# Low-part subtraction of the four activation sums in the seven-product blocks moved from the Vector engine to GpSimd, with TensorE's waits on it renumbered

A Trainium2 kernel in raw Bass, reviewed for correctness before it was run.

## The reference

~~~python
import jax, jax.numpy as jnp
from jax import lax
import numpy as np
D_MODEL = 1024
BATCH = 1
SEQ = 2048
DEPTH = 1
DEC_BATCH = 1
DEC_SEQ = 64
PAST_LEN = 1024
CHUNK = 64
N_BRANCH = 4
W_BR = D_MODEL // 2
GMLP_CHUNK = 128
GMLP_HEADS = 4
GMLP_HD = W_BR // GMLP_HEADS
CONV_K = 31
POOL_WINDOWS = (2, 4, 8, 16)
POOL_GROUPS = len(POOL_WINDOWS)
POOL_GD = W_BR // POOL_GROUPS
POOL_STATE = max(POOL_WINDOWS) - 1
SHORT_K = 3
N_PARTS = 12
N_IN = N_PARTS * W_BR + N_BRANCH * D_MODEL
SPLITS = tuple(W_BR * i for i in range(1, N_PARTS + 1))
EPS = 1e-6
kernel_name = 'hybrid_gated_branch_streaming_step'
def rmsnorm(x, g):
    xf = x.astype(jnp.float32)
    r = lax.rsqrt(jnp.mean(xf * xf, axis=-1, keepdims=True) + EPS)
    return (xf * r).astype(x.dtype) * g
def layernorm(x, g, b):
    xf = x.astype(jnp.float32)
    mu = jnp.mean(xf, axis=-1, keepdims=True)
    var = jnp.mean(jnp.square(xf - mu), axis=-1, keepdims=True)
    return ((xf - mu) * lax.rsqrt(var + EPS)).astype(x.dtype) * g + b
def causal_depthwise(ext, w):
    c = ext.shape[-1]
    return lax.conv_general_dilated(ext, w[:, None, :].astype(ext.dtype), window_strides=(1,),
                                    padding='VALID', dimension_numbers=('NWC', 'WIO', 'NWC'),
                                    feature_group_count=c)
def gmlp_spatial(u, v, w_s, b_s):
    bsz, t, _ = v.shape
    ln = min(t, GMLP_CHUNK)
    n = t // ln
    mask = jnp.tril(jnp.ones((ln, ln), v.dtype))
    w = w_s[:, :ln, :ln] * mask
    vc = v.reshape(bsz, n, ln, GMLP_HEADS, GMLP_HD)
    mixed = jnp.einsum('hts,bnshc->bnthc', w, vc) + b_s[:, :ln].T[None, None, :, :, None]
    return u * mixed.reshape(bsz, t, W_BR)
def multiscale_pool(ext, start_pos, pool_w, pool_scale):
    bsz = ext.shape[0]
    t = ext.shape[1] - POOL_STATE
    xf = ext.astype(jnp.float32)
    cs = jnp.concatenate([jnp.zeros_like(xf[:, :1]), jnp.cumsum(xf, axis=1)], axis=1)
    pos = start_pos + jnp.arange(t)
    x_tok = xf[:, POOL_STATE:]
    outs = []
    for g, w in enumerate(POOL_WINDOWS):
        sl = slice(g * POOL_GD, (g + 1) * POOL_GD)
        hi = cs[:, POOL_STATE + 1:, sl]
        lo = cs[:, POOL_STATE + 1 - w:POOL_STATE + 1 - w + t, sl]
        cnt = jnp.minimum(pos + 1, w).astype(jnp.float32)[None, :, None]
        outs.append((hi - lo) / cnt - x_tok[:, :, sl])
    p = jnp.stack(outs, axis=2).astype(ext.dtype)
    p = jnp.einsum('btgc,gcd->btgd', p, pool_w).reshape(bsz, t, W_BR)
    return p * pool_scale
def trunk(x, conv_states, pool_states, short_states, start_pos, g_pre, g_post, w_in, b_gate,
          ln_v_g, ln_v_b, w_s, b_s, conv_b_w, conv_b_bias, ln_b_g, ln_b_b, pool_w, pool_scale,
          conv_d_w, w_branch, w_out):
    bsz, t, _ = x.shape
    new_conv, new_pool, new_short, v_rows = [], [], [], []
    for l in range(DEPTH):
        h = rmsnorm(x, g_pre[l])
        proj = h @ w_in[l]
        (a_u, a_v, a_z, b_a, b_b, b_z, c_x, c_z, d_b, d_c, d_x, d_z,
         gate_logits) = jnp.split(proj, SPLITS, axis=-1)
        v_n = layernorm(a_v, ln_v_g[l], ln_v_b[l])
        out_a = gmlp_spatial(a_u, v_n, w_s[l], b_s[l]) * jax.nn.silu(a_z)
        glu = b_a * jax.nn.sigmoid(b_b)
        ext_b = jnp.concatenate([conv_states[l], glu], axis=1)
        cb = causal_depthwise(ext_b, conv_b_w[l]) + conv_b_bias[l]
        out_b = jax.nn.silu(layernorm(cb, ln_b_g[l], ln_b_b[l])) * jax.nn.silu(b_z)
        ext_c = jnp.concatenate([pool_states[l], c_x], axis=1)
        out_c = multiscale_pool(ext_c, start_pos, pool_w[l], pool_scale[l]) * jax.nn.silu(c_z)
        ext_d = jnp.concatenate([short_states[l], d_c * d_x], axis=1)
        out_d = d_b * causal_depthwise(ext_d, conv_d_w[l]) * jax.nn.silu(d_z)
        gates = jax.nn.sigmoid(gate_logits + b_gate[l]).reshape(bsz, t, N_BRANCH, D_MODEL)
        merged = gates[:, :, 0] * (out_a @ w_branch[l, 0])
        merged = merged + gates[:, :, 1] * (out_b @ w_branch[l, 1])
        merged = merged + gates[:, :, 2] * (out_c @ w_branch[l, 2])
        merged = merged + gates[:, :, 3] * (out_d @ w_branch[l, 3])
        y = merged @ w_out[l]
        x = x + rmsnorm(y, g_post[l])
        new_conv.append(ext_b[:, -(CONV_K - 1):])
        new_pool.append(ext_c[:, -POOL_STATE:])
        new_short.append(ext_d[:, -(SHORT_K - 1):])
        v_rows.append(v_n)
    return x, jnp.stack(new_conv), jnp.stack(new_pool), jnp.stack(new_short), jnp.stack(v_rows)
def setup_inputs(seed: int = 0) -> dict:
    key = jax.random.key(seed)
    ks = jax.random.split(key, 22)
    n = jax.random.normal
    f32 = jnp.float32
    return {
        'x_prompt': n(ks[0], (BATCH, SEQ, D_MODEL), f32),
        'x_sample': n(ks[1], (DEC_BATCH, DEC_SEQ, D_MODEL), f32),
        'state_conformer_conv': 0.5 * n(ks[2], (DEPTH, DEC_BATCH, CONV_K - 1, W_BR), f32),
        'state_pool': n(ks[3], (DEPTH, DEC_BATCH, POOL_STATE, W_BR), f32),
        'state_short_conv': 0.5 * n(ks[4], (DEPTH, DEC_BATCH, SHORT_K - 1, W_BR), f32),
        'g_pre': 1.0 + 0.05 * n(ks[5], (DEPTH, D_MODEL), f32),
        'g_post': 1.0 + 0.05 * n(ks[6], (DEPTH, D_MODEL), f32),
        'w_in': n(ks[7], (DEPTH, D_MODEL, N_IN), f32) * D_MODEL ** -0.5,
        'b_gate': 0.02 * n(ks[8], (DEPTH, N_BRANCH * D_MODEL), f32),
        'ln_v_g': 1.0 + 0.05 * n(ks[9], (DEPTH, W_BR), f32),
        'ln_v_b': 0.02 * n(ks[10], (DEPTH, W_BR), f32),
        'w_s': n(ks[11], (DEPTH, GMLP_HEADS, GMLP_CHUNK, GMLP_CHUNK), f32) * GMLP_CHUNK ** -0.5,
        'b_s': 1.0 + 0.1 * n(ks[12], (DEPTH, GMLP_HEADS, GMLP_CHUNK), f32),
        'conv_b_w': n(ks[13], (DEPTH, CONV_K, W_BR), f32) * CONV_K ** -0.5,
        'conv_b_bias': 0.02 * n(ks[14], (DEPTH, W_BR), f32),
        'ln_b_g': 1.0 + 0.05 * n(ks[15], (DEPTH, W_BR), f32),
        'ln_b_b': 0.02 * n(ks[16], (DEPTH, W_BR), f32),
        'pool_w': n(ks[17], (DEPTH, POOL_GROUPS, POOL_GD, POOL_GD), f32) * POOL_GD ** -0.5,
        'pool_scale': 1.0 + 0.1 * n(ks[18], (DEPTH, W_BR), f32),
        'conv_d_w': n(ks[19], (DEPTH, SHORT_K, W_BR), f32) * SHORT_K ** -0.5,
        'w_branch': n(ks[20], (DEPTH, N_BRANCH, W_BR, D_MODEL), f32) * W_BR ** -0.5,
        'w_out': n(ks[21], (DEPTH, D_MODEL, D_MODEL), f32) * D_MODEL ** -0.5,
    }
def reference(x_prompt, x_sample, state_conformer_conv, state_pool, state_short_conv, g_pre, g_post,
              w_in, b_gate, ln_v_g, ln_v_b, w_s, b_s, conv_b_w, conv_b_bias, ln_b_g, ln_b_b,
              pool_w, pool_scale, conv_d_w, w_branch, w_out):
    assert x_sample.shape[1] <= CHUNK
    weights = (g_pre, g_post, w_in, b_gate, ln_v_g, ln_v_b, w_s, b_s, conv_b_w, conv_b_bias,
               ln_b_g, ln_b_b, pool_w, pool_scale, conv_d_w, w_branch, w_out)
    bp = x_prompt.shape[0]
    dt = x_prompt.dtype
    zc = jnp.zeros((DEPTH, bp, CONV_K - 1, W_BR), dt)
    zp = jnp.zeros((DEPTH, bp, POOL_STATE, W_BR), dt)
    zs = jnp.zeros((DEPTH, bp, SHORT_K - 1, W_BR), dt)
    y_prompt, conv_p, pool_p, short_p, _ = trunk(x_prompt, zc, zp, zs, 0, *weights)
    y_sample, conv_s, pool_s, short_s, v_s = trunk(x_sample, state_conformer_conv, state_pool,
                                                   state_short_conv, PAST_LEN, *weights)
    return (y_prompt, y_sample, conv_p, pool_p, short_p, conv_s, pool_s, short_s, v_s)
_drawn_inputs = setup_inputs
def setup_inputs(seed=0):
    import zlib
    import numpy as np
    out = dict(_drawn_inputs(seed))
    spreads = {}
    factors = {'state_short_conv': 8.768,
     'b_gate': 8.0,
     'ln_v_b': 2.725,
     'conv_b_bias': 6.788,
     'ln_b_g': 3.954,
     'ln_b_b': 23.286,
     'state_pool': 3.302,
     'pool_scale': 3.015,
     'b_s': 3.374}
    for name, (base, spread) in spreads.items():
        noise = np.random.default_rng([zlib.crc32(name.encode()), seed]).standard_normal(out[name].shape)
        drawn = base * np.exp(spread * noise) if base else spread * noise
        out[name] = __import__('jax').numpy.asarray(drawn.astype(out[name].dtype))
    for name, factor in factors.items():
        out[name] = (out[name] * factor).astype(out[name].dtype)
    return out
~~~

## The kernel before

This version passed the check below.

Parts that the change does not touch are left out, as marked.

~~~python
import concourse.bass as bass
from concourse import mybir
F32 = mybir.dt.float32
F32R = mybir.dt.float32r
ALU = mybir.AluOpType
ACT = mybir.ActivationFunctionType
P = 128
DM = 1024
WB = 512
SEQ = 2048
DEC = 64
KT = DM // P
CT = WB // P
CK = 31
CH = CK - 1
PH = 15
SH = 2
EPS = 1e-6
BLK = 512
TPB = BLK // P
NBLK = SEQ // BLK
WMAX = BLK + DEC
RING = 4
AHEAD = RING - 1
SECTIONS = [("B", 8), ("V", 4), ("C", 8), ("M", 8), ("G0", 16), ("D", 16), ("G1", 16),
            ("G2", 12), ("Z", 4), ("G2b", 4), ("G3", 16), ("O", 8)]
GATED = {"G0": (0, 0), "G1": (1, 0), "G2": (2, 0), "G2b": (2, 6), "G3": (3, 0)}
# ... lines 28 to 33 left out
UPB, MAIN = _u, _m
NU = UPB * NBLK
SEVEN = [("G0", 3), ("D", 8), ("G1", 4), ("G2", 4), ("Z", 2), ("G3", 4)]
PAIRS = [(n, q) for n, c in SEVEN for q in range(c)]
PAIR_TILE = [MAIN0["G2b"] if (n, q) == ("G2", 3) else MAIN0[n] + 2 * (q + (n == "G0")) for n, q in PAIRS]
PAIR_CHUNK = [0]
for _n, _q in PAIRS:
    PAIR_CHUNK.append(PAIR_CHUNK[-1] + (9 if _n[0] == "G" else 7))
NPAIR = len(PAIRS)
NCHUNK = PAIR_CHUNK[-1]
SEVEN_AT = UNIT0["G0"] + 4
SEVEN_UNITS = UNIT0["O"] - SEVEN_AT
SEVEN_SIGS = 42
CHUNKS = 8
TOK = 2
N1 = WMAX - TOK * P
SEVEN0 = 1
HW = WB // 2
SUM_AT = (1, 2, 3, 5)
PAIR_UNITS = []
# ... lines 54 to 59 left out
PAIR_OF = {u: p for p, us in enumerate(PAIR_UNITS) for u in us}
SUM_RANK = {p: n for n, p in enumerate(sorted(range(NPAIR), key=lambda p: PAIR_UNITS[p]))}
A_U, A_V, A_Z, B_A, B_B, B_Z, C_X, C_Z, D_B, D_C, D_X, D_Z = range(12)
BRANCHES = [2, 0, 3, 1]
OUTBUF = [0, 1, 0, 1]
COLS = {}
# ... lines 66 to 71 left out
NCOLS = _o
# ... lines 73 to 91 left out
SIDE = side_jobs()
def is_seven(j):
    return j >= SEVEN0
def unit_pieces(name, r):
    if name[0] == "G":
# ... lines 97 to 101 left out
def chunk_stream():
    stream, pair_at, unit_at, counted, last_of = [], {}, {}, 0, []
    def put(src, done):
        stream.append(src)
        last_of.append(done)
    for j in range(SEVEN0, NBLK):
        if j > SEVEN0:
            for name, count in SECTIONS:
                for r in range(4 if name == "G0" else count):
# ... lines 111 to 133 left out
STREAM, STREAM_DONE, PAIR_AT, UNIT_AT = chunk_stream()
NS = len(STREAM)
TURN = (NS - 1) % CHUNKS // 2 + 1
def build(nc, x_t, x_rows, w_main, w_branch, cols, rows, bs_rows, ws_t, mask_t, pool_w, ident_in,
# ... lines 138 to 168 left out
    s_parts = nc.dram_tensor("s_parts", (NPAIR, P, 4, WB), F32).ap()
    split_main = nc.dram_tensor("split_main", (MAIN, P, 2, DM), F32).ap()
    split_branch = nc.dram_tensor("split_branch", (4 * KT, P, 2, WB), F32).ap()
    GL = CH + BLK + CH + DEC
# ... lines 173 to 177 left out
    EL = PH + BLK + PH + DEC + 2
# ... lines 179 to 234 left out
    nhalf = sb("nhalf", [P, 8])
    t_hi, t_lo, t_sum = {}, {}, {}
    for j in range(SEVEN0, NBLK):
        hw = (WMAX if j == NBLK - 1 else BLK) // 2
        part = CT * hw * 4
# ... lines 240 to 243 left out
        for n, t in enumerate((1, 2, 3, 4)):
            t_hi[j, t] = sb(f"t_hi{j}_{t}", [P, CT, hw], F32R, addr=t_at[2 * n])
            t_lo[j, t] = sb(f"t_lo{j}_{t}", [P, CT, hw], F32R, addr=t_at[2 * n + 1])
            t_sum[j, t] = sb(f"t_sum{j}_{t}", [P, CT, hw], addr=t_at[2 * n + 1])
    assert at[0] <= nc.sbuf_usable_end, (at[0], nc.sbuf_usable_end)
    acc = nc.alloc_psum_tensor("acc", [P, 2, 2, 512], F32).ap()
    side = nc.alloc_psum_tensor("side", [P, 2, 1024], F32).ap()
# ... lines 251 to 279 left out
    c_hi_done, c_lo_done = sem("c_hi_done"), sem("c_lo_done")
    t_summed, t_hi_done, t_lo_done = sem("t_summed"), sem("t_hi_done"), sem("t_lo_done")
    chunk_landed = [sem(f"chunk_landed{c}") for c in range(CHUNKS)]
    chunk_done, p1_copied = sem("chunk_done"), sem("p1_copied")
# ... lines 284 to 318 left out
    EARLY = 6
# ... lines 320 to 339 left out
    def gp(j, p):
        return (j - SEVEN0) * NPAIR + p
    def sum_no(j, p, at):
        return 4 * gp(j, p) + SUM_AT.index(at)
# ... lines 344 to 348 left out
    def sigs_before(j, p):
        n = sum(q % 2 if name == "D" else 2 for name, q in PAIRS[:p])
        return n + (j - SEVEN0) * sum(q % 2 if name == "D" else 2 for name, q in PAIRS)
    def unrolled(eng, j, start, end, body):
        if j:
# ... lines 354 to 357 left out
    END_TILES = [(0, P), (P, P), (2 * P, N1 - 2 * P)]
# ... lines 359 to 361 left out
    Y_GROUPS = [(0, CT), (CT, KT)]
# ... lines 363 to 386 left out
    def _(sp):
# ... lines 388 to 450 left out
        def load_chunk(n):
            if n < CHUNKS:
                sp.wait_ge(acc_done, SEVEN0 * UPB + SEVEN_AT - RING + n // 2 + 1)
            else:
                of, count = STREAM_DONE[n - CHUNKS]
                sp.wait_ge(acc_done if of == "unit" else chunk_done, count)
            dst = chunk_raw[n % CHUNKS][:, :] if STREAM[n][0] == "sum" else f(chunk[n % CHUNKS])
            sp.dma_start(dst, chunk_source(*STREAM[n])).then_inc(chunk_landed[n % CHUNKS], 16)
        for j in range(1, SEVEN0 + 1):
            for name, count in SECTIONS:
                if is_seven(j) and name == "D":
# ... lines 462 to 486 left out
                sp.dma_start(y_rows[(NBLK - 1) * BLK + t * P:(NBLK - 1) * BLK + (t + 1) * P, hf * WB:(hf + 1) * WB], y_g[:, t, hf * WB:(hf + 1) * WB]).then_inc(tok_stored, 16)
        sp.wait_ge(tok_stored, 32 * TOK)
    @blk.gpsimd
    def _(pool):
        def lo(u, n):
            pool.wait_ge(w_hi_done, u + 1)
            s, p = u % RING, PAIR_OF.get(u)
            if p is not None and u == PAIR_UNITS[p][1]:
                pair_weights(p)
            pool.tensor_tensor(w_lo[s][:, 0:n], w_raw[s][:, 0:n], f(w_hi[s])[:, 0:n],
                               ALU.subtract).then_inc(w_lo_done, 1)
        def pair_weights(p):
            (a11, a12), (a21, a22) = ([w_raw[u % RING][:, c * WB:(c + 1) * WB] for c in range(2)]
                                      for u in PAIR_UNITS[p])
            s1, s2, s3, s4 = (s_sum[:, c, :] for c in range(4))
            if SUM_RANK[p]:
                pool.wait_ge(s_stored, 16 * SUM_RANK[p])
            pool.tensor_tensor(s3, a21, a11, ALU.subtract)
            pool.drain()
            pool.tensor_tensor(s1, a22, a21, ALU.add)
            pool.tensor_tensor(s2, a22, s3, ALU.add)
            pool.drain()
            pool.tensor_tensor(s4, a12, s2, ALU.subtract)
            pool.drain().then_inc(s_summed, 1)
        def tick(u):
            if u + AHEAD < UPB:
                lo(u + AHEAD, unit_tiles(u + AHEAD) * P)
        def chunk_low(j, p, at):
            n = PAIR_AT[j, p][0] + at
            pool.wait_ge(c_hi_done, sum_no(j, p, at) + 1)
            pool.tensor_tensor(chunk[n % CHUNKS][:, 1, :], chunk_raw[n % CHUNKS][:, :], f(chunk[n % CHUNKS])[:, 0, :],
                               ALU.subtract).then_inc(c_lo_done, 1)
        powers = [0]
        def power(n, rows=P):
            powers[0] += 1
            pool.wait_ge(msq_ready, powers[0])
            pool.tensor_tensor(rstd[0:rows, 0:n], msq[0:rows, 0:n], nhalf[0:rows, 0:n],
                               ALU.pow).then_inc(rstd_ready, 1)
        pool.memset(nhalf[:, :], -0.5)
        pool.memset(halo_g[:, :, :], 0.0)
        pool.memset(halo_c[:, :, :], 0.0)
        pool.memset(halo_d[:, :, :], 0.0)
        pool.drain().then_inc(halo_zeroed, 1)
        pool.wait_ge(halo_zeroed, 1)
        def h_part(j, k):
            pool.wait_ge(h_hi_done, j * KT + k + 1)
            w = width(j)
            pool.tensor_tensor(h_lo[:, k, 0:w], x_home(j)[:, k, 0:w], f(h_hi)[:, k, 0:w], ALU.subtract).then_inc(h_ready, 1)
        pool.wait_ge(w_lo_done, 2)
        lo(2, DM)
        power(TPB + 1)
        for name, count in SECTIONS:
            for r in range(count):
                tick(UNIT0[name] + r)
                if name == "B" and 2 <= r < 6:
                    h_part(0, 2 * (r - 2))
                if (name, r) == ("C", 1):
                    power(TPB)
                if (name, r) in (("G2", 9), ("G3", 3)):
                    power(TPB + 1)
                if name == "O":
                    h_part(1, r)
        for j in range(1, NBLK):
            last = j == NBLK - 1
            power(TPB + 1)
            power(TPB)
            if last:
                power(1, DEC)
            for at in SUM_AT[:3]:
                chunk_low(j, 0, at)
            for p, pair in enumerate(PAIRS):
                chunk_low(j, p, SUM_AT[3])
                if pair == ("G2", 2) or pair == ("G3", 0) and not last:
                    power(TPB + 1)
                if p + 1 < NPAIR:
                    for at in SUM_AT[:3]:
                        chunk_low(j, p + 1, at)
            if not last:
                for k in range(KT):
                    h_part(j + 1, k)
        power(len(END_TILES))
        for t in range(TOK):
            power(1)
    @blk.scalar
    def _(act):
        def hi(u, r, n, first=False):
            s = r % RING
            act.wait_ge(w_landed[s], (u // RING + 1) * 16 if isinstance(u, int) else u)
            act.activation(w_hi[s][:, 0:n], w_raw[s][:, 0:n], ACT.Copy).then_inc(w_hi_done, 1)
        def tick(j, u, r, like):
            if j or isinstance(u, int) and u + AHEAD >= UPB:
                return
            s = (r + AHEAD) % RING
            n = unit_tiles(like + AHEAD) * P
            if not isinstance(u, int) or u >= 1:
                act.wait_ge(acc_done, u)
            stored = (u - r) * (16 // RING) + (r + AHEAD) // RING * 16
            if not isinstance(u, int) or stored:
                act.wait_ge(split_stored[s], stored)
            act.wait_ge(w_landed[s], (u - r) * (16 // RING) + ((r + AHEAD) // RING + 1) * 16)
            act.activation(w_hi[s][:, 0:n], w_raw[s][:, 0:n], ACT.Copy).then_inc(w_hi_done, 1)
        def done(u):
            act.wait_ge(acc_done, u + 1)
# ... lines 590 to 593 left out
        def t_cast(j, t):
            act.wait_ge(t_summed, t + 4 * (j - SEVEN0))
            act.activation(t_hi[j, t][:, :, :], t_sum[j, t][:, :, :], ACT.Copy).then_inc(t_hi_done, 1)
        def copy_p1(j, p):
            if p and PAIRS[p - 1][0] in "DZ":
                act.wait_ge(pair_used, 2 * gp(j, p))
            elif p or j > SEVEN0:
                act.wait_ge(pair_sig, sigs_before(j, p))
            act.wait_ge(chunk_done, chunk_no(j, p) + 1)
            act.activation(quarters(j)[3], banks(j, p)[0], ACT.Copy).then_inc(p1_copied, 1)
        def ln_sigmoid(j, c):
            act.wait_ge(ln_ready, j * CT + c + 1)
            if c >= 2:
                act.wait_ge(ln_used, CT * (j - SEVEN0) + c - 1)
            act.activation(ext[c % 2][:, 0:width(j)], cb[:, c, 0:width(j)], ACT.Sigmoid,
                           bias=c1("ln_b", c), scale=c1("ln_g", c)).then_inc(lnsig_ready, 1)
# ... lines 610 to 864 left out
    def _(dve):
# ... lines 866 to 877 left out
        def rstd_diag(j, half=False, split=True):
# ... lines 879 to 881 left out
            if split and not half:
                dve.tensor_copy(rstd_hi[:, 0:n], rstd[:, 0:n])
                dve.drain()
                dve.tensor_tensor(rstd_lo[:, 0:n], rstd[:, 0:n], f(rstd_hi)[:, 0:n], ALU.subtract)
                dve.drain()
                parts = [(diag_hi, f(rstd_hi)), (diag_lo, rstd_lo)]
# ... lines 888 to 924 left out
        def result(j, buf, c, semaphore=None, before=None):
# ... lines 926 to 931 left out
            else:
                dve.drain()
            dve.tensor_tensor(lo, tmp[:, 0:w], f(hi), ALU.subtract).then_inc(res_ready, 1)
        def conv_step(j, t):
            dve.drain()
# ... lines 937 to 949 left out
        def w_low(u):
            dve.wait_ge(w_hi_done, u + 1)
            dve.tensor_tensor(w_lo[u][:, :], w_raw[u][:, :], f(w_hi[u]), ALU.subtract).then_inc(w_lo_done, 1)
        w_low(0)
        dve.wait_ge(first_loaded, 32)
        for k in range(KT):
            dve.wait_ge(xg_hi_done, k + 1)
            dve.scalar_tensor_tensor(xg_lo(k), xr[:, k, 0:BLK], c1("g_pre", k), f(xg_hi(k)),
                                     ALU.mult, ALU.subtract).then_inc(xg_ready, 1)
        w_low(1)
        for k in range(1, KT):
# ... lines 961 to 969 left out
        dve.drain()
        dve.tensor_tensor(poolw_lo[:, :, :], poolw[:, :, :], f(poolw_hi)[:, :, :], ALU.subtract)
        dve.wait_ge(halo_zeroed, 1)
        dve.drain().then_inc(const_ready, 1)
        row0 = side[:, (SIDE["H", 0] + 1) % 2, 0:BLK]
        dve.wait_ge(side_done, SIDE["H", 0] + 2)
        def h_odd(k):
            dve.wait_ge(h_hi_done, k + 1)
            dve.tensor_tensor(h_lo[:, k, 0:BLK], xr[:, k, 0:BLK], f(h_hi)[:, k, 0:BLK],
                              ALU.subtract).then_inc(h_odd_ready, 1)
        for k in range(KT):
            x_scaled(0, k, SIDE["H", 0] + 1)
# ... lines 982 to 984 left out
        for j in range(NBLK):
# ... lines 986 to 1047 left out
            def v_norm(t, n, r, src):
                dve.tensor_scalar(v_n[0:n, t, :], src, mv[0:n, t, 0:1], rstd[0:n, r:r + 1],
                                  ALU.subtract, ALU.mult)
            for t in range(TPB):
                v_norm(t, P, t, v_tile(t))
# ... lines 1053 to 1068 left out
            def pool_chunk(c):
# ... lines 1070 to 1082 left out
                for t0, n, c0 in segments(j, PH):
                    dve.scalar_tensor_tensor(ps[:, t0:t0 + n], src[:, c0:c0 + n], 1.0 / win, e[:, c0:c0 + n],
                                             ALU.mult, ALU.subtract)
                if j == 0:
                    dve.drain()
# ... lines 1088 to 1090 left out
                    dve.drain()
                    dve.tensor_tensor(ps[:, 0:m], ps[:, 0:m], e[:, PH:PH + m], ALU.subtract)
                dve.drain()
                dve.tensor_copy(out_hi[1][:, c, 0:w], ps[:, 0:w])
                dve.drain()
                dve.tensor_tensor(out_lo[1][:, c, 0:w], ps[:, 0:w], f(out_hi[1])[:, c, 0:w],
                                  ALU.subtract).then_inc(pooled_ready, 1)
                dve.tensor_copy(halo_c[:, c, :], e[:, BLK:BLK + PH])
                if last:
                    dve.tensor_copy(smp_c[:, c, :], e[:, PH + BLK + DEC:2 * PH + BLK + DEC])
                dve.drain().then_inc(ext_used, 1)
            for i in range(2):
# ... lines 1103 to 1109 left out
                    u = ub + UNIT0["C"] + 4 * i + 2 + c % 2
                    dve.wait_ge(z_sig_ready, j * 16 + c + 1)
                    ready_at(u % 2, u // 2)
                    k = SIDE["P", j] + c
                    dve.wait_ge(side_done, k + 1)
                    dve.drain()
                    dve.scalar_tensor_tensor(tmp[:, 0:w], side[:, k % 2, 0:w], c1("pool_scale", c),
                                             sig[c % 2][:, 0:w], ALU.mult, ALU.mult)
                    dve.drain().then_inc(side_free, 1)
                    dve.tensor_tensor(tmp[:, 0:w], tmp[:, 0:w], zc[c % 2][:, 0:w], ALU.mult)
                    dve.drain()
                    result(j, 0, c, before=sig_used)
                if is_seven(j):
                    conv_step(j, 8 + 2 * i)
                    conv_step(j, 9 + 2 * i)
            def t_sums(*steps):
                hw = half(j)
                ht = [[f(h)[:, c0:c0 + CT, s:s + hw] for h in (h_hi, h_lo)]
                      for c0, s in ((0, 0), (0, hw), (CT, 0), (CT, hw))]
                b11, b12, b21, b22 = ht
                terms = {1: (b12[0], b11[0], b12[1], b11[1]), 2: (b22[0], t_sum[j, 1], b22[1]),
                         3: (b12[0], b22[0], b12[1], b22[1]), 4: (b21[0], t_sum[j, 2], b21[1])}
                for t, n in steps:
                    x, y, *more = terms[t]
                    dve.drain()
                    if n == 0:
                        ins = dve.tensor_tensor(t_sum[j, t][:, :, :], x, y, ALU.subtract)
                    else:
                        ins = dve.tensor_tensor(t_sum[j, t][:, :, :], t_sum[j, t][:, :, :], more[n - 1],
                                                ALU.add if n == 1 else ALU.subtract)
                    if n == len(more):
                        ins.then_inc(t_summed, 1)
            def t_low(t):
                dve.wait_ge(t_hi_done, t + 4 * (j - SEVEN0))
                dve.tensor_tensor(t_lo[j, t][:, :, :], t_sum[j, t][:, :, :], f(t_hi[j, t])[:, :, :],
                                  ALU.subtract).then_inc(t_lo_done, 1)
            for c in range(CT):
                u = ub + UNIT0["M"] + 2 * c
                k = SIDE["M", j] + c
                dve.wait_ge(side_done, k + 1)
                dve.drain()
                dve.scalar_tensor_tensor(tmp[:, 0:BLK].rearrange("p (a t) -> p a t", t=P),
                                         side[:, k % 2, 0:BLK].rearrange("p (a t) -> p a t", t=P), c1("lnv_g", c),
                                         bs_bc[:, c, :].unsqueeze(1).to_broadcast([P, TPB, P]), ALU.mult, ALU.add)
                if last:
                    dve.scalar_tensor_tensor(tmp[:, BLK:WMAX], side[:, k % 2, BLK:WMAX], c1("lnv_g", c),
                                             bs_bc[:, c, 0:DEC], ALU.mult, ALU.add)
                dve.drain().then_inc(side_free, 1)
                ready_at(0, u // 2)
                dve.tensor_tensor(tmp[:, 0:w], tmp[:, 0:w], cpy[c % 2][:, 0:w], ALU.mult)
                dve.drain().then_inc(cpy_used, 1)
                dve.wait_ge(z_sig_ready, j * 16 + 4 + c + 1)
                ready_at(1, u // 2)
                dve.tensor_tensor(tmp[:, 0:w], tmp[:, 0:w], sig[c % 2][:, 0:w], ALU.mult)
                dve.drain()
                dve.tensor_tensor(tmp[:, 0:w], tmp[:, 0:w], zc[c % 2][:, 0:w], ALU.mult)
                dve.drain().then_inc(sig_used, 1)
                result(j, 1, c)
                if is_seven(j) and c < 3:
                    if j == SEVEN0 and c == 0:
                        dve.wait_ge(s_stored, 16 * NPAIR)
                    conv_step(j, 12 + c)
                    t_sums(*[((1, 0),), ((1, 1), (1, 2)), ((2, 0), (2, 1))][c])
                elif not is_seven(j) and c % 2:
                    conv_step(j, 4 + c // 2)
            def x_stats(m):
                t, h = m // 2, m % 2
                if m == 0:
# ... lines 1178 to 1191 left out
            def mean_squares(parts):
# ... lines 1193 to 1202 left out
                msqs[0] += 1
            def merge(ph, start, end, conv_at=None, after=(), before=()):
                u0 = ub + UNIT0[f"G{ph}"]
                if ph == 2 and start == 3:
                    u0 = ub + UNIT0["G2b"] - 12
                def body(i):
                    for r in range(2):
# ... lines 1210 to 1231 left out
                        dve.drain()
                        if after and m in after:
                            after[m]()
                        if conv_at is not None:
                            conv_step(j, m + conv_at)
                        dve.drain()
                after, before = dict(after), dict(before)
                dve.drain()
                if ph >= 2:
# ... lines 1241 to 1288 left out
            def ln_sum():
# ... lines 1290 to 1297 left out
                dve.tensor_tensor(sum_lo[:, 0:w], sq_y[:, 0:w], f(sum_hi)[:, 0:w],
                                  ALU.subtract).then_inc(sums_ready, 1)
            def ln_centre(k):
                dve.wait_ge(side_done, k + 1)
# ... lines 1302 to 1322 left out
            def seven_gates(k):
# ... lines 1324 to 1333 left out
                for t in range(2):
                    seven_merge(p, t)
                pair_sums(p + 1, lambda: ln_centre(k))
                ln_squares(0, CT)
                for t in range(2):
                    seven_merge(p + 1, t)
                pair_sums(p + 2, lambda: rstd_sum(j, k + 1))
                rstd_diag(j)
                for t in range(2):
                    seven_merge(p + 2, t)
                pair_sums(p + 3, lambda: ln_scale(k))
                for t in range(2):
                    for c in (2 * t, 2 * t + 1):
# ... lines 1347 to 1354 left out
                for q in range(2):
                    pair_sums(p + q)
                    for t in range(2):
                        c = 2 * q + t
                        dve.wait_ge(pair_sig, sigs_before(j, p + q) + 1 + t)
                        dve.drain()
                        dve.tensor_tensor(tmp[:, 0:w], cb[:, c, 0:w], sig[t][:, 0:w], ALU.mult)
                        dve.drain()
                        dve.tensor_tensor(tmp[:, 0:w], tmp[:, 0:w], zc[t][:, 0:w], ALU.mult)
                        dve.drain().then_inc(pair_used, 1)
                        result(j, 1, c)
                p += 2
                if not last:
                    x_mean_squares()
                for q in range(4):
                    pair_sums(p + q, (lambda: h_row_copy(j + 1)) if q == 2 and not last else None)
                    for t in range(2):
                        seven_merge(p + q, t)
                    if q == 0 and not last:
                        rstd_diag(j + 1)
                dve.drain().then_inc(sig_used, SEVEN_SIGS)
                if not last:
                    dve.drain().then_inc(cpy_used, CT)
                    x_scale_all(j + 1)
            def split_merged(m):
                b, c = m // CT, m % CT
                src, hi, lo = merged[:, m, 0:w], merged_hi[b][:, c, 0:w], merged_lo[b][:, c, 0:w]
                dve.tensor_copy(hi, src)
                dve.drain()
                dve.tensor_tensor(lo, src, f(hi), ALU.subtract).then_inc(merge_ready, 1)
            if is_seven(j):
                t_sums((3, 0), (3, 1), (3, 2))
                def fourth_and_lows():
                    t_sums((4, 0), (4, 1))
                    for t in (2, 3, 1, 4):
                        t_low(t)
                merge(0, 0, 1, after={0: fourth_and_lows})
            else:
                merge(0, 0, 4, conv_at=6)
            def body_d(i, par):
                u = ub + UNIT0["D"]
                e = ext[0]
                dve.tensor_copy(e[:, 0:SH], halo_d[:, i, :])
                if last:
                    dve.tensor_copy(e[:, SH + BLK:2 * SH + BLK], smp_d[:, i, :])
                half = u // 2 + 2 * i
                ready_at(0, half)
                dve.wait_ge(acc_done, u + 4 * i + 2)
                for t0, m, c0, b, a0 in pieces(j, SH):
                    ins = dve.tensor_tensor(e[:, c0:c0 + m], acc[:, 1, b, a0:a0 + m], cpy[par][:, t0:t0 + m],
                                            ALU.mult)
                ins.then_inc(acc_free[1], 1)
                dve.drain().then_inc(cpy_used, 1)
                for tap in range(3):
                    for t0, m, c0 in segments(j, SH):
                        src, dst = e[:, c0 - SH + tap:c0 - SH + tap + m], tmp[:, t0:t0 + m]
                        if tap == 0:
                            dve.tensor_scalar(dst, src, c1("short_w", i * 3), None, ALU.mult)
                        else:
                            dve.scalar_tensor_tensor(dst, src, c1("short_w", i * 3 + tap), dst, ALU.mult, ALU.add)
                    dve.drain()
                dve.tensor_copy(halo_d[:, i, :], e[:, BLK:BLK + SH])
                if last:
                    dve.tensor_copy(smp_d[:, i, :], e[:, SH + BLK + DEC:2 * SH + BLK + DEC])
                dve.wait_ge(acc_done, u + 4 * i + 3)
                dve.tensor_tensor(tv(tmp, j), accv(0, j), tv(tmp, j), ALU.mult).then_inc(acc_free[0], 1)
                conv_step(j, 14 + 2 * i)
                dve.wait_ge(z_sig_ready, j * 16 + 8 + i + 1)
                ready_at(1, half + 1)
# ... lines 1424 to 1473 left out
            else:
                for i in range(CT):
                    body_d(i, i % 2)
                merge(1, 0, 4, conv_at=22)
                k = SIDE["L", j]
                def last_step():
                    conv_step(j, 30)
                    ln_sum()
                merge(2, 0, 1, after={0: last_step})
                ln_centre(k)
                ln_squares(0, 2)
                merge(2, 1, 2, after={2: lambda: ln_squares(2, 4)})
                rstd_sum(j, k + 1)
                merge(2, 2, 3, before={4: lambda: rstd_diag(j)})
                ln_scale(k)
                for c in range(CT):
# ... lines 1490 to 1502 left out
                dve.drain()
                merge(2, 3, 4)
                x_mean_squares()
                merge(3, 0, 1)
                rstd_diag(j + 1)
                merge(3, 1, 2)
                h_row_copy(j + 1)
                merge(3, 2, 4)
                x_scale_all(j + 1)
            if last:
# ... lines 1513 to 1573 left out
    def _(pe):
# ... lines 1575 to 1581 left out
        def run_unit(j, u, half, r, rhs_hi, rhs_lo, nk, per_k=None):
            s, slot = r % 2, r % RING
            if not isinstance(half, int) or half >= 1:
                pe.wait_ge(acc_free[s], half)
            if j <= SEVEN0:
                weights_ready(j, u, slot)
            for k in range(nk):
                if per_k:
                    per_k(k)
                wk = slice(k % CT * P, (k % CT + 1) * P)
                if j > SEVEN0:
                    if k % CT == 0:
                        landed(UNIT_AT[u] + k // CT)
# ... lines 1595 to 1602 left out
        def section(j, name, start, end, body):
# ... lines 1604 to 1607 left out
            else:
                each(pe, start, end, lambda i: body(i, i * 4 + u0, i * 2 + u0 // 2))
        def full(j):
            return lambda i, u, half, r: run_unit(j, u + r, half + r // 2, r, h_hi, h_lo, KT)
        def slot_free(k):
            if not isinstance(k, int) or k >= 2:
# ... lines 1614 to 1687 left out
        for j in range(NBLK):
# ... lines 1689 to 1691 left out
            for r in range(8):
# ... lines 1693 to 1695 left out
                else:
                    run_unit(j, u, u // 2, r, h_hi, h_lo, KT,
                             (lambda k: h_wait(j, k)) if r == (0 if j else EARLY) else None)
                if j == 0 and r == 3:
                    pe.wait_ge(const_ready, 1)
# ... lines 1701 to 1708 left out
            for r in range(4):
                if j > SEVEN0:
                    for kk in range(2):
                        landed(UNIT_AT[uv + r] + kk)
# ... lines 1713 to 1777 left out
            h11, h21, h22 = ([h[:, c0:c0 + CT, t0:t0 + hw] for h in (h_hi, h_lo)]
                             for c0, t0 in ((0, 0), (CT, 0), (CT, hw)))
            tt = {n: [t_hi[j, n], t_lo[j, n]] for n in range(1, 5)} if is_seven(j) else {}
            def product(n, rhs, bank, summed=None):
                if summed is None:
# ... lines 1783 to 1793 left out
                wt = chunk[n % CHUNKS]
                for k in range(CT):
                    for c, (w_part, rhs) in enumerate(((0, out_hi[b]), (0, out_lo[b]), (1, out_hi[b]))):
                        for t, (t0, m_) in enumerate(tiles(j)):
                            ins = pe.matmul(side[:, m % 2, t * 512:t * 512 + m_], wt[:, w_part, k * P:(k + 1) * P],
                                            rhs[:, k, t0:t0 + m_],
                                            start=(k == 0 and c == 0), stop=(k == CT - 1 and c == 2))
                ins.then_inc(chunk_done, 1)
            def l_job(k, n):
                slot_free(k)
                pe.wait_ge(sums_ready, n)
                for t0, m in side_pieces(j):
                    for c, part in enumerate((sum_hi, sum_lo)):
                        ins = pe.matmul(side[:, k % 2, t0:t0 + m], ones[:, :], part[:, t0:t0 + m],
                                        start=(c == 0), stop=(c == 1))
                ins.then_inc(side_done, 1)
            def seven_pairs():
                u0, kl, kh = ub + SEVEN_AT, SIDE["L", j], SIDE.get(("H", j + 1))
                pe.wait_ge(side_free, kl)
                for p, (name, q) in enumerate(PAIRS):
                    n, g = PAIR_AT[j, p][0], gp(j, p)
                    bank = banks(j, p)
                    same = (name, q) != ("G1", 0) and (name != "D" or q == 0)
                    if p == 0:
                        pe.wait_ge(acc_free[0], u0 // 2)
                    elif same:
                        pe.wait_ge(pair_summed, 6 * g - 2)
                    else:
                        pe.wait_ge(pair_summed, 6 * g - 6)
                        pe.wait_ge(pair_used, 2 * gp(j, PAIRS.index(("D", 0))))
                    product(n, h11, bank[0])
                    if p == 0:
                        pe.wait_ge(t_lo_done, 4 * (j - SEVEN0) + 1)
                    elif same:
                        pe.wait_ge(pair_summed, 6 * g - 1)
                    product(n + 1, tt[2], bank[1], sum_no(j, p, 1))
                    if p == 0:
                        pe.wait_ge(acc_free[1], u0 // 2)
                        pe.wait_ge(t_lo_done, 4 * (j - SEVEN0) + 2)
                    elif same:
                        pe.wait_ge(pair_summed, 6 * g)
                    product(n + 2, tt[3], bank[2], sum_no(j, p, 2))
                    if name == "G2" and q:
                        pe.wait_ge(pair_used, 2 * g)
                        if q == 1:
                            l_job(kl, 2 * j + 1)
                        elif q == 2:
                            pe.wait_ge(sums_ready, 2 * j + 2)
                            sum_job(j, kl + 1, sq_y, mean_wb[:, 0:1])
                        else:
                            row_job(j, kl + 2)
                    if name == "G3" and q == 2 and not last:
                        pe.wait_ge(pair_used, 2 * g)
                        row_job(j + 1, kh)
                    if p == 0:
                        pe.wait_ge(t_lo_done, 4 * (j - SEVEN0) + 3)
                    product(n + 3, tt[1], bank[3], sum_no(j, p, 3))
                    pe.wait_ge(p1_copied, g + 1)
                    product(n + 4, h21, bank[0])
                    pe.wait_ge(pair_summed, 6 * g + 1)
                    product(n + 5, h22, bank[1], sum_no(j, p, 5))
                    pe.wait_ge(pair_summed, 6 * g + 2)
                    if p == 0:
                        pe.wait_ge(t_lo_done, 4 * (j - SEVEN0) + 4)
                    product(n + 6, tt[4], bank[2])
                    if name[0] == "G":
                        ph = GATED[name][0]
                        if q == 0:
                            pe.wait_ge(res_ready, 16 * j + 4 * ph + 4)
                        for t in range(2):
                            if g:
                                pe.wait_ge(pair_used, 2 * g - 1 + t)
                            if name == "G2" and q and t == (kl + q - 1) % 2:
                                pe.wait_ge(side_free, kl + q)
                            if name == "G3" and q == 2 and not last and t == kh % 2:
                                pe.wait_ge(side_free, kh + 1)
                            branch_unit(n + 7 + t, OUTBUF[ph], gate_unit(p, t))
            def body4(i, u, half):
                for r in range(4):
                    run_unit(j, u + r, half + r // 2, r, h_hi, h_lo, KT)
            if is_seven(j):
                gated(0, 0, 1)
                seven_pairs()
            else:
                gated(0, 0, 4)
                section(j, "D", 0, 4, body4)
                gated(1, 0, 4)
                def ln_sum_job():
                    pe.wait_ge(sums_ready, 2 * j + 2)
                    sum_job(j, SIDE["L", j] + 1, sq_y, mean_wb[:, 0:1])
                gated(2, 0, 1)
                gated(2, 1, 2, lambda: l_job(SIDE["L", j], 2 * j + 1))
                gated(2, 2, 3, ln_sum_job)
                uz = ub + UNIT0["Z"]
# ... lines 1888 to 1898 left out
            def out_weights(u, k):
                if j < SEVEN0:
                    weights_ready(j, u + k, k % RING)
                    return [w_pair[k % RING][:, :, hf * WB:(hf + 1) * WB] for hf in range(2)]
# ... lines 1903 to 1906 left out
                if k < RING:
                    slot = (k + TURN) % RING
                    pe.wait_ge(w_landed[slot], (SEVEN0 * UPB + SEVEN_AT) * (16 // RING) + 16)
                    return w_near[:, slot, :, :]
                pe.wait_ge(far_landed[k % RING], 16)
# ... lines 1912 to 1968 left out
        k0 = SIDE["Y", NBLK]
        tok_tile(0, {(1, 0): lambda: end_sum_job(k0), (1, 6): lambda: end_row_job(k0 + 1)})
        tok_tile(1)
    block.__exit__(None, None, None)
_OUTS = [("y_t", (P, KT, N1)), ("y_rows", (SEQ - BLK + TOK * P, DM)), ("conv_p", (P, CT, CH)), ("pool_p", (P, CT, PH)),
         ("short_p", (P, CT, SH)), ("conv_s", (P, CT, CH)), ("pool_s", (P, CT, PH)), ("short_s", (P, CT, SH)),
         ("v_s", (DEC, WB))]
def kernel(x_prompt, x_sample, state_conformer_conv, state_pool, state_short_conv, g_pre, g_post, w_in,
# ... lines 1977 to 1984 left out
    w_in, w_br, w_o = (np.asarray(a)[0] for a in (w_in, w_branch, w_out))
    part = lambda p, c: tiles_of(w_in, p * WB + c * P)
    gate = lambda b, m: tiles_of(w_in, 12 * WB + b * DM + m * P)
    main = []
    for name, n in SECTIONS:
# ... lines 1990 to 2004 left out
        else:
            ph, m0 = GATED[name]
            main += [gate(BRANCHES[ph], m0 + m) for m in range(n // 2)]
    chan = lambda a: np.asarray(a).reshape(-1, P).T
    taps = lambda a: np.asarray(a)[0].reshape(-1, CT, P).transpose(2, 1, 0)
    inv_count = np.broadcast_to(1.0 / np.arange(1, 17, dtype=np.float32), (P, 16))
    cols = np.concatenate([chan(b_gate), taps(conv_b_w).reshape(P, -1), chan(conv_b_bias), chan(ln_b_g),
# ... lines 2012 to 2031 left out
    for name, a in arrays.items():
        a = np.ascontiguousarray(a)
        ins[f"in_{name}"] = a
        args.append(nc.dram_tensor(f"in_{name}", a.shape, mybir.dt.from_np(a.dtype), kind="ExternalInput").ap())
    for name, shape in _OUTS:
        args.append(nc.dram_tensor(f"out_{name}", shape, F32, kind="ExternalOutput").ap())
    build(nc, *args)
    r = run_bass_kernel_spmd(nc, [ins], core_ids=[0]).results[0]
    got = {name: r[f"out_{name}"] for name, _ in _OUTS}
    rows_back = lambda a: a.transpose(2, 1, 0).reshape(1, 1, a.shape[2], WB)
    y = np.concatenate([got["y_rows"], got["y_t"].transpose(2, 1, 0).reshape(-1, DM)]).reshape(1, SEQ + DEC, DM)
    return (y[:, :SEQ], y[:, SEQ:],
# ... lines 2044 to 2047 left out
~~~

## The change

In blocks 1 to 3 the seven-product scheme needs four sums of `h` quadrants, each split into a rounded high part and a low remainder. The change takes the four low-part subtractions off the busy Vector engine and gives them to GpSimd, which is otherwise waiting at that point. GpSimd makes lows 1, 2 and 3 before the first pair's chunk lows and low 4 after three of them. TensorE's first-pair waits on `t_lo_done` are renumbered for the new order 1, 2, 3, 4.

~~~diff
--- before.py
+++ after.py
@@ -515,8 +515,12 @@
             n = PAIR_AT[j, p][0] + at
             pool.wait_ge(c_hi_done, sum_no(j, p, at) + 1)
             pool.tensor_tensor(chunk[n % CHUNKS][:, 1, :], chunk_raw[n % CHUNKS][:, :], f(chunk[n % CHUNKS])[:, 0, :],
                                ALU.subtract).then_inc(c_lo_done, 1)
+        def t_low(j, t):
+            pool.wait_ge(t_hi_done, t + 4 * (j - SEVEN0))
+            pool.tensor_tensor(t_lo[j, t][:, :, :], t_sum[j, t][:, :, :], f(t_hi[j, t])[:, :, :],
+                               ALU.subtract).then_inc(t_lo_done, 1)
         powers = [0]
         def power(n, rows=P):
             powers[0] += 1
             pool.wait_ge(msq_ready, powers[0])
@@ -551,10 +555,13 @@
             power(TPB + 1)
             power(TPB)
             if last:
                 power(1, DEC)
+            for t in (1, 2, 3):
+                t_low(j, t)
             for at in SUM_AT[:3]:
                 chunk_low(j, 0, at)
+            t_low(j, 4)
             for p, pair in enumerate(PAIRS):
                 chunk_low(j, p, SUM_AT[3])
                 if pair == ("G2", 2) or pair == ("G3", 0) and not last:
                     power(TPB + 1)
@@ -1138,12 +1145,8 @@
                         ins = dve.tensor_tensor(t_sum[j, t][:, :, :], t_sum[j, t][:, :, :], more[n - 1],
                                                 ALU.add if n == 1 else ALU.subtract)
                     if n == len(more):
                         ins.then_inc(t_summed, 1)
-            def t_low(t):
-                dve.wait_ge(t_hi_done, t + 4 * (j - SEVEN0))
-                dve.tensor_tensor(t_lo[j, t][:, :, :], t_sum[j, t][:, :, :], f(t_hi[j, t])[:, :, :],
-                                  ALU.subtract).then_inc(t_lo_done, 1)
             for c in range(CT):
                 u = ub + UNIT0["M"] + 2 * c
                 k = SIDE["M", j] + c
                 dve.wait_ge(side_done, k + 1)
@@ -1383,13 +1386,9 @@
                 dve.drain()
                 dve.tensor_tensor(lo, src, f(hi), ALU.subtract).then_inc(merge_ready, 1)
             if is_seven(j):
                 t_sums((3, 0), (3, 1), (3, 2))
-                def fourth_and_lows():
-                    t_sums((4, 0), (4, 1))
-                    for t in (2, 3, 1, 4):
-                        t_low(t)
-                merge(0, 0, 1, after={0: fourth_and_lows})
+                merge(0, 0, 1, after={0: lambda: t_sums((4, 0), (4, 1))})
             else:
                 merge(0, 0, 4, conv_at=6)
             def body_d(i, par):
                 u = ub + UNIT0["D"]
@@ -1822,15 +1821,15 @@
                         pe.wait_ge(pair_summed, 6 * g - 6)
                         pe.wait_ge(pair_used, 2 * gp(j, PAIRS.index(("D", 0))))
                     product(n, h11, bank[0])
                     if p == 0:
-                        pe.wait_ge(t_lo_done, 4 * (j - SEVEN0) + 1)
+                        pe.wait_ge(t_lo_done, 4 * (j - SEVEN0) + 2)
                     elif same:
                         pe.wait_ge(pair_summed, 6 * g - 1)
                     product(n + 1, tt[2], bank[1], sum_no(j, p, 1))
                     if p == 0:
                         pe.wait_ge(acc_free[1], u0 // 2)
-                        pe.wait_ge(t_lo_done, 4 * (j - SEVEN0) + 2)
+                        pe.wait_ge(t_lo_done, 4 * (j - SEVEN0) + 3)
                     elif same:
                         pe.wait_ge(pair_summed, 6 * g)
                     product(n + 2, tt[3], bank[2], sum_no(j, p, 2))
                     if name == "G2" and q:
@@ -1844,10 +1843,8 @@
                             row_job(j, kl + 2)
                     if name == "G3" and q == 2 and not last:
                         pe.wait_ge(pair_used, 2 * g)
                         row_job(j + 1, kh)
-                    if p == 0:
-                        pe.wait_ge(t_lo_done, 4 * (j - SEVEN0) + 3)
                     product(n + 3, tt[1], bank[3], sum_no(j, p, 3))
                     pe.wait_ge(p1_copied, g + 1)
                     product(n + 4, h21, bank[0])
                     pe.wait_ge(pair_summed, 6 * g + 1)
~~~

## The check

The check is the build for the chip, then a run in the instruction-level simulator with its race detector on. The run must end, and the outputs must be finite and agree with the reference within bounds. The ways it can end:

A. it passes
B. a data race: two accesses to the same memory (SBUF, PSUM or DRAM) that nothing orders, a PSUM bank conflict among them
C. a semaphore race: a wait that different increments can meet, or an increment or clear that is not ordered with a wait and can change what the wait sees
D. deadlock or hang: instructions wait on each other for ever, whether the build finds the cycle, the simulator stops, or the run times out
E. NaN or inf turns up in an output or on the way
F. wrong values: finite, but they differ from the reference by more than the check allows
G. a read of memory that was never written or still holds another tile's data, or an access out of bounds
H. the build refuses the kernel: no space, an operand or instruction that the hardware rules do not allow, or a check of the builder such as low-precision accumulation
I. the chip stops the program with an error

## The review, before the run

**Storage of the sums (highest risk).** `t_lo[j, t]` and `t_sum[j, t]` are both allocated with `addr=t_at[2 * n + 1]`. The low part therefore overwrites its own raw sum. `t_low` is a destructive update of `t_sum`, and it must come after every reader of the raw sum.

Each raw sum has two kinds of reader:
- ACT reads it in `t_cast`. This is ordered: `pool.wait_ge(t_hi_done, t + 4 * (j - SEVEN0))`.
- The Vector engine reads two of them again. `terms` has `2: (b22[0], t_sum[j, 1], b22[1])` and `4: (b21[0], t_sum[j, 2], b21[1])`. Step (2,0) reads raw T1, and step (4,0) reads raw T2.

Before the change, all four lows ran on the Vector engine after `t_sums((4, 0), (4, 1))`. Program order, with the `dve.drain()` before each step in `t_sums`, kept both reads ahead of the overwrites. Now the overwrite is on another engine. The Trainium skill's architecture page says engines run separate instruction streams and synchronize only through semaphores.

**Trace for j = 1.**
- In M, c = 1 finishes T1, so `t_summed` is 1. c = 2 does (2,0) and (2,1), so `t_summed` is 2.
- After M, T3 brings it to 3.
- T4 runs inside `merge(0, 0, 1, after={0: ...})`, behind the m = 0 gate.
- `t_cast(1, 2)` needs only `t_summed` ≥ 2, and GpSimd's `t_low(1, 2)` needs only `t_hi_done` ≥ 2. Neither mentions step (4,0).

GpSimd's earlier waits in the block are `power(TPB + 1)` and `power(TPB)`, plus `power(1, DEC)` in the last block. They appear to be met by statistics finished before the M section consumes `v_n`, so they give no order after (4,0).

**Could hidden ACT code supply the order?** The old version limits this. The Vector engine waited there for `t_hi_done` 2, 3, 1 and 4 right after step (4,1). Cast 2 therefore could not depend on any later Vector signal. Step (4,0) carries no increment, and (4,1) carries only `t_summed` = 4. The shown cast 2 waits for 2, and the counts imply cast order 1, 2, 3, 4. So nothing visible puts GpSimd's write of `t_lo[j, 2]` after the Vector read of `t_sum[j, 2]`.

T1 has the same shape: `t_low(j, 1)` against step (2,0). There the ACT position might happen to give an order. T2 is the firmer case. It repeats for j = 1, 2, 3 over 4×256, 4×256 and 4×288 floats per partition. If GpSimd wins, T4 becomes B21 minus a small remainder, so values would be wrong too. The race detector needs only the missing order.

**Counts.** `t_lo_done` still rises four times per block, now from GpSimd alone. The first pair waits for +2 before `tt[2]`, +3 before `tt[3]` and +4 before `tt[4]`. `tt[1]` is covered by the +3 wait. These are correct.

**Progress.** GpSimd now blocks on T1 to T3 before the chunk lows. Those sums need M and Vector work, whose `power` calls came earlier. `t_low(j, 4)` precedes `chunk_low(j, 0, 5)`, and T4 needs only the m = 0 gate. TensorE's product n+1 needs lows 1 and 2 and chunk low 1. No cycle was found.

**Reuse in the next block.** TensorE reads `t_lo` after its waits, and later Vector progress depends on those products. The `s_stored` wait still precedes T1 in block 1, and GpSimd's write follows it through `t_summed` and `t_hi_done`. Safe.

**Operands.** The GpSimd subtraction is SBUF only, with equal shapes. Its in-place update is elementwise at the same positions. Nothing is read before it is written, and the arithmetic is unchanged.

**Least trust:** `for t in (1, 2, 3): t_low(j, t)` on GpSimd, against step (4,0) reading `t_sum[j, 2]`.

Chances: A 6%, B 84%, C 1%, D 2%, E 0.5%, F 5%, G 1%, H 0.3%, I 0.2%.

Forecast: B.

## The result

The version failed with a data race.

~~~text
RaceCondition: Single-core race (core 0)
WRITE(t_lo1_1_149) without proper synchronization with prior op READ(t_sum1_1_150) which is DVE instruction #640, but this WRITE is only synchronized with DVE instructions through #629.
Prior Instruction I-7464 : DVE TensorTensor out=[dt.float32@t_sum1_2_153_set:[[1024, 128], [1, 1024]]] in=[dt.float32@h_hi_49_set+2560:[[4608, 128], [576, 4], [1, 256]], dt.float32@t_sum1_1_150_set:[[1024, 128], [1, 1024]]] op=AluOpType.subtract 
Current Instruction I-2891 :  PL TensorTensor wait:S[t_hi_done]>=1 out=[dt.float32r@t_lo1_1_149_set:[[1024, 128], [1, 1024]]] in=[dt.float32@t_sum1_1_150_set:[[1024, 128], [1, 1024]], dt.float32@t_hi1_1_148_set:[[1024, 128], [1, 1024]]] op=AluOpType.subtract  update:S[t_lo_done]++1
~~~

## The repair

A later version passed the same check. Against the failing version:

~~~diff
--- before.py
+++ after.py
@@ -510,20 +510,20 @@
             pool.drain().then_inc(s_summed, 1)
         def tick(u):
             if u + AHEAD < UPB:
                 lo(u + AHEAD, unit_tiles(u + AHEAD) * P)
         def chunk_low(j, p, at):
             n = PAIR_AT[j, p][0] + at
             pool.wait_ge(c_hi_done, sum_no(j, p, at) + 1)
             pool.tensor_tensor(chunk[n % CHUNKS][:, 1, :], chunk_raw[n % CHUNKS][:, :], f(chunk[n % CHUNKS])[:, 0, :],
                                ALU.subtract).then_inc(c_lo_done, 1)
-        def t_low(j, t):
-            pool.wait_ge(t_hi_done, t + 4 * (j - SEVEN0))
+        def t_low(j, t, casts):
+            pool.wait_ge(t_hi_done, casts + 4 * (j - SEVEN0))
             pool.tensor_tensor(t_lo[j, t][:, :, :], t_sum[j, t][:, :, :], f(t_hi[j, t])[:, :, :],
                                ALU.subtract).then_inc(t_lo_done, 1)
         powers = [0]
         def power(n, rows=P):
             powers[0] += 1
             pool.wait_ge(msq_ready, powers[0])
             pool.tensor_tensor(rstd[0:rows, 0:n], msq[0:rows, 0:n], nhalf[0:rows, 0:n],
                                ALU.pow).then_inc(rstd_ready, 1)
         pool.memset(nhalf[:, :], -0.5)
@@ -550,23 +550,23 @@
                     power(TPB + 1)
                 if name == "O":
                     h_part(1, r)
         for j in range(1, NBLK):
             last = j == NBLK - 1
             power(TPB + 1)
             power(TPB)
             if last:
                 power(1, DEC)
-            for t in (1, 2, 3):
-                t_low(j, t)
+            for t, casts in ((1, 2), (3, 3), (2, 4)):
+                t_low(j, t, casts)
             for at in SUM_AT[:3]:
                 chunk_low(j, 0, at)
-            t_low(j, 4)
+            t_low(j, 4, 4)
             for p, pair in enumerate(PAIRS):
                 chunk_low(j, p, SUM_AT[3])
                 if pair == ("G2", 2) or pair == ("G3", 0) and not last:
                     power(TPB + 1)
                 if p + 1 < NPAIR:
                     for at in SUM_AT[:3]:
                         chunk_low(j, p + 1, at)
             if not last:
                 for k in range(KT):
@@ -1380,20 +1380,20 @@
                     dve.drain().then_inc(cpy_used, CT)
                     x_scale_all(j + 1)
             def split_merged(m):
                 b, c = m // CT, m % CT
                 src, hi, lo = merged[:, m, 0:w], merged_hi[b][:, c, 0:w], merged_lo[b][:, c, 0:w]
                 dve.tensor_copy(hi, src)
                 dve.drain()
                 dve.tensor_tensor(lo, src, f(hi), ALU.subtract).then_inc(merge_ready, 1)
             if is_seven(j):
-                t_sums((3, 0), (3, 1), (3, 2))
-                merge(0, 0, 1, after={0: lambda: t_sums((4, 0), (4, 1))})
+                t_sums((3, 0), (3, 1), (3, 2), (4, 0), (4, 1))
+                merge(0, 0, 1)
             else:
                 merge(0, 0, 4, conv_at=6)
             def body_d(i, par):
                 u = ub + UNIT0["D"]
                 e = ext[0]
                 dve.tensor_copy(e[:, 0:SH], halo_d[:, i, :])
                 if last:
                     dve.tensor_copy(e[:, SH + BLK:2 * SH + BLK], smp_d[:, i, :])
                 half = u // 2 + 2 * i
@@ -1816,19 +1816,19 @@
                     if p == 0:
                         pe.wait_ge(acc_free[0], u0 // 2)
                     elif same:
                         pe.wait_ge(pair_summed, 6 * g - 2)
                     else:
                         pe.wait_ge(pair_summed, 6 * g - 6)
                         pe.wait_ge(pair_used, 2 * gp(j, PAIRS.index(("D", 0))))
                     product(n, h11, bank[0])
                     if p == 0:
-                        pe.wait_ge(t_lo_done, 4 * (j - SEVEN0) + 2)
+                        pe.wait_ge(t_lo_done, 4 * (j - SEVEN0) + 3)
                     elif same:
                         pe.wait_ge(pair_summed, 6 * g - 1)
                     product(n + 1, tt[2], bank[1], sum_no(j, p, 1))
                     if p == 0:
                         pe.wait_ge(acc_free[1], u0 // 2)
                         pe.wait_ge(t_lo_done, 4 * (j - SEVEN0) + 3)
                     elif same:
                         pe.wait_ge(pair_summed, 6 * g)
                     product(n + 2, tt[3], bank[2], sum_no(j, p, 2))
~~~

## Which parts matter

Each of these was run through the same check:

- only the part of the repair at lines 1389 to 1390 (from `t_sums((3, 0), (3, 1), (3, 2))`) of the failing version: failed with a data race, as before
- only the part of the repair at lines 1825 to 1825 (from `pe.wait_ge(t_lo_done, 4 * (j - SEVEN0) + 2)`) of the failing version: failed with a data race, as before
- the repair without its part at lines 1389 to 1390 (from `t_sums((3, 0), (3, 1), (3, 2))`) of the failing version: passed the check
- the repair without its part at lines 1825 to 1825 (from `pe.wait_ge(t_lo_done, 4 * (j - SEVEN0) + 2)`) of the failing version: passed the check

## Why

**The fault.** `t_lo[j, t]` and `t_sum[j, t]` are both placed with `addr=t_at[2 * n + 1]`, so making a low part destroys its raw sum. Raw sum 1 is still an input afterwards: `terms` has `2: (b22[0], t_sum[j, 1], b22[1])`, read in step (2,0). Raw sum 2 is likewise read in step (4,0).

Before the change, all four lows ran on the Vector engine after `t_sums((4, 0), (4, 1))`. Program order, with the `dve.drain()` before each step in `t_sums`, therefore protected both reads. The change moved the lows to GpSimd and kept only `pool.wait_ge(t_hi_done, t + 4 * (j - SEVEN0))`. That wait proves the sum has been cast. It does not prove that the sum's last reader has run.

**The message.** The names `t_lo1_1` and `t_sum1_1` give j = 1, t = 1, so the wait is 1 + 4·0 = 1, as printed: `wait:S[t_hi_done]>=1`.

The prior instruction subtracts `t_sum1_1` from `h_hi` at offset 2560. That offset is 4·576 + 256, the start of `b22`, so the instruction is step (2,0).

Step (1,2), in the c = 1 trip of the M loop, raises `t_summed` to 1. Cast 1 then raises `t_hi_done` to 1, and GpSimd may write. Step (2,0) comes only in the c = 2 trip. The tool saw order through DVE #629, while the read is #640. Which line #629 is cannot be told from the printed text.

**What removes it.** The loop `for t, casts in ((1, 2), (3, 3), (2, 4))`, with the new wait in `t_low`, removes the race.
- Low 1 now waits for cast 2. That cast waits for `t_summed` 2, which is raised by step (2,1), after step (2,0) and a drain.
- Low 2 waits for cast 4, which waits for step (4,1), after step (4,0).
- Sum 3 has no later reader in `terms`, so its wait stays at 3. `t_low(j, 4, 4)` is the old wait in the new form.

This is a real cure: the last read now precedes the write through a chain of semaphores. The chain assumes that casts run in the order 1 to 4. Their call sites are not printed.

**What does not.** The move of sum 4 ahead of `merge(0, 0, 1)` (lines 1389 to 1390) failed alone, and the repair passed without it. It lets sum 4 be made before the merge, now that low 2 waits for it. A gain in time would be a guess (not run).

The TensorE wait raised from +2 to +3 (line 1825) also failed alone, and the repair passed without it. In the new order low 2 is third, so +3 is the exact count for `tt[2]`. The +2 was probably harmless because `product(n + 1, tt[2], bank[1], sum_no(j, p, 1))` also needs the low of its weight sum, and GpSimd issues that chunk low after the three `t_low` calls. The wait inside `product` is not printed.

**Not settled.** The GpSimd part alone, without both other parts, was not run. The race on sum 2 was never reported, since the tool stopped at sum 1. It follows only from the code. Whether the outputs would have been wrong was not shown either.

## On a chip

It could do harm on a chip: if GpSimd's write lands before step (2,0) reads, sum 2 is built from a small remainder instead of sum 1, and sum 4, built from sum 2, is wrong as well, and nothing in the printed code would report it. This rests on the shared address in the code and on the Trainium skill's "The Big Picture" page, which says engines run in parallel and meet only through semaphores; no chip run is shown.

## The review in hindsight

The review was right in letter and mechanism. The deciding step was noticing that `t_lo` and `t_sum` share `addr=t_at[2 * n + 1]`, then listing the later readers in `terms` and asking which semaphore covers them.

It put first the case that the tool did not report; the tool reports a race and ranks nothing. It wrote of sum 1: "There the ACT position might happen to give an order. T2 is the firmer case." The tool stopped at sum 1, and its least-trusted place pairs the loop with step (4,0), not step (2,0). The caution had some ground, because the old Vector waits do not fix where cast 1 stands among the other ACT work, and those lines are left out. The printed wait, `t_hi_done` ≥ 1, requires nothing after step (1,2).

Its finding that the `t_lo_done` counts were correct is consistent with the runs: the line 1825 change alone did not cure the failure.

## What to carry to other kernels

When work moves from one engine to another, list every reader of the buffer it overwrites, including readers under another name at the same address. Program order on the old engine, together with its drains, may have been the only thing holding the write back. A wait that proves the input is ready does not prove that its other readers are finished. Here the cure was to wait for the count raised after the last reader.
